# A change to a kernel

A Trainium2 kernel in raw Bass. Each change is traced through the code before it is run; then its result is given, and at the end why.

## The inputs

From the reference program:

~~~python
D_MODEL = 1024
BATCH = 1
SEQ = 512
DEPTH = 2
N_MIXERS = 2
N_META = 16
N_HEADS = 8
HEAD_DIM = D_MODEL // (2 * N_HEADS)
V_DIM = 2 * HEAD_DIM
CONV_WIDTH = 3
CONV_GROUPS = 8
D_FF = 4 * D_MODEL
Q_BLOCK = 128
RMS_EPS = 1e-6
N_ATTN_LAYERS = (DEPTH + 1) // 2
N_CONV_LAYERS = DEPTH // 2
DEPTH_2 = 1
CHUNK = 64
D_MIX = D_MODEL
D_POOL = D_MIX // 2
POOL_WINDOWS = (2, 4, 8, 16)
N_POOL_GROUPS = len(POOL_WINDOWS)
POOL_GROUP = D_POOL // N_POOL_GROUPS
D_RWKV = D_MIX - D_POOL
RWKV_HEAD = 64
N_RWKV_HEADS = D_RWKV // RWKV_HEAD
DECAY_LORA = 64
AAA_LORA = 64
D_SHIFT = 3 * D_RWKV + DECAY_LORA + AAA_LORA
D_IN = 2 * D_POOL + D_SHIFT + D_RWKV
NORM_EPS = 1e-6
GN_EPS = 64e-5
_drawn_inputs = setup_inputs
def setup_inputs(seed=0):
    out = dict(first_inputs(seed))
    for name, value in second_inputs(seed + 1).items():
        if name != "x":
            out[name + "_2"] = value
    return out
def setup_inputs(seed=0):
    import zlib
    import numpy as np
    out = dict(_drawn_inputs(seed))
    spreads = {}
    factors = {'pool_scale_2': 7.931,
     'a0_2': 6.386,
     'k_k_2': 21.71,
     'k_a_2': 3.415,
     'gn_gain_2': 6.109,
     'gn_bias_2': 28.195}
    for name, (base, spread) in spreads.items():
        noise = np.random.default_rng([zlib.crc32(name.encode()), seed]).standard_normal(out[name].shape)
        drawn = base * np.exp(spread * noise) if base else spread * noise
        out[name] = __import__('jax').numpy.asarray(drawn.astype(out[name].dtype))
    for name, factor in factors.items():
        out[name] = (out[name] * factor).astype(out[name].dtype)
    return out
~~~

## The kernel

This version passes the check below. Parts that the changes do not touch are left out, as marked.

~~~python
from contextlib import ExitStack
import math
import numpy as np
import concourse.bass as bass
from concourse import mybir
F32 = mybir.dt.float32
F32R = mybir.dt.float32r
ACT = mybir.ActivationFunctionType
ALU = mybir.AluOpType
P = 128
D = 1024
KT = D // P
META, SEQ = 16, 512
TOK = META + SEQ
HEADS = 8
CW = 3
FF_CHUNKS = 4
EPS = 1e-6
LAM_INIT = 0.8 - 0.6 * math.exp(-0.3 * 0)
MASKED = -1e32
ALL = (0, TOK)
NEED = (META - (CW - 1), TOK)
OUT = (META, TOK)
SPLIT = META + SEQ // 2
BANK = 512
V_NORM, V_SUBLN, V_CONV, V_LAM = 0, 64, 65, 89
V_N2 = V_LAM + 256
V_POOL, V_MU = V_N2 + 8, V_N2 + 12
V_W0 = V_MU + 13
V_A0, V_KK, V_KA, V_RK, V_GG, V_GB, V_FG = (V_W0 + 4 * i for i in range(1, 8))
V_END = V_FG + 8
C_IDENT, C_ONES, C_DIST = 0, P, 2 * P
C_BLK = C_DIST + TOK
C_MDL, C_MR, C_ME, C_MD = C_BLK + P, C_BLK + 2 * P, C_BLK + 2 * P + 64, C_BLK + 3 * P
C_RESET = C_MD + 64
C_PFIX = C_RESET + SEQ
C_END = C_PFIX + 4 * 16
HD = 64
CH = 64
SUB = 16
NCH = SEQ // CH
PAIRS = 4
GN_EPS = 64e-5
DECAY = math.exp(-0.5)
# ... lines 45 to 51 stand in the diff
O2_EARLY = OPEN * (KT - 1)
def where(cols):
    a, b = cols
    off = BANK - SPLIT
    return [(a, SPLIT, a + off, BANK), (SPLIT, b, BANK, b + off)], slice(a + off, b + off)
def part(cols, half=None):
    return where(cols)[0] if half is None else [where(cols)[0][half]]
def block_part(cols, half=None):
    if cols[1] - cols[0] > BANK:
        return part(cols, half)
    mid = BANK + SPLIT - cols[0]
    return [[(*cols, BANK, 2 * BANK)], [(cols[0], SPLIT, BANK, mid)], [(SPLIT, cols[1], mid, 2 * BANK)]][
        0 if half is None else half + 1]
def block_slice(cols):
    p = block_part(cols)
    return slice(p[0][2], p[-1][3])
def tokens(cols, half=None, off=0):
    p = part(cols, half)
    return slice(p[0][0] - off, p[-1][1] - off)
def x_base(fill):
    return 0 if fill == 0 else KT + 2 * KT * (fill - 1)
def sq_base(s):
    return x_base(s // 2)
def stat_count(s, half=None):
    return 1 if s == 0 else 2 * s + (half or 0)
HELD = 4
BESIDE, ALONE = (4, 5), (0, 1, 2, 3, 6, 7)
LAST_ORDER = (0, 1, 2, 4, 3, 6, 5, 7)
POST_SQ, POST_ADD = KT + HELD, KT + HELD - 2
def half_square(j, half):
    return j + 1 + (HELD if half else 0)
def half_added(j, half):
    return j + 1 + (HELD - 1 if half else 0)
def held(cols, j, half):
    w = cols[1] - cols[0]
    first = SPLIT - cols[0]
    if half is None:
        return [(j, 0, 0, w)] if w <= BANK else [(j, 0, 0, first), ((6, 7, 4, 5)[j], 0, first, w)]
    if half == 0:
        return [(j, 0, 0, first)]
    return [(j, first, first, w)] if w <= BANK else [((6, 7, 4, 5)[j], 0, first, w)]
def program(nc, xT, vecs, consts, mats, weights, out):
    NBLK = weights.shape[0]
    with ExitStack() as whole:
        def sb(name, shape, dt=F32, ctx=whole):
            return ctx.enter_context(nc.sbuf_tensor(name, shape, dt))
        def sem(name):
            return whole.enter_context(nc.semaphore(name))
        hres = sb("hres", [P, KT, TOK])
        vec = sb("vec", [P, V_END])
        con = sb("con", [P, C_END])
        raw = sb("raw", [P, 2, D])
        whi = sb("whi", [P, 4, D], F32R)
        wlo = sb("wlo", [P, 4, D], F32R)
        sq = sb("sq", [P, 2, TOK])
        acc = sb("acc", [P, TOK])
        rms = sb("rms", [P, TOK])
        rstd = sb("rstd", [P, 2, TOK])
        t1 = sb("t1", [P, 2, TOK])
        eps_t = sb("eps_t", [P, 2])
        warm = sb("warm", [P, 1])
        mat = sb("mat", [P, 2 * SEQ])
        first = ExitStack()
        xh = sb("xh", [P, KT, TOK], F32R, first)
        xl = sb("xl", [P, KT, TOK], F32R, first)
        NW = NEED[1] - NEED[0]
        ah = [sb("ah0", [P, KT, NW], F32R, first)]
        al = [sb("al0", [P, KT, NW], F32R, first)]
        with ExitStack() as attn:
            qT, kT, vT = (sb(n, [P, 2, TOK], F32, attn) for n in ("qT", "kT", "vT"))
            o_all = sb("o_all", [P, 2, 5, P], F32, attn)
            biasT = sb("biasT", [P, 2, TOK], F32, attn)
            negs = sb("negs", [P, 2, 2, TOK], F32, attn)
            prob = sb("prob", [P, 2, 2, TOK], F32, attn)
            aT = sb("aT", [P, 2, 5, P], F32, attn)
            vtok = sb("vtok", [P, 2, 5, P], F32, attn)
            o_sc = sb("o_sc", [P, 2, 5, P], F32, attn)
            o_sq = sb("o_sq", [P, P], F32, attn)
            nmax = sb("nmax", [P, 2, 40], F32, attn)
            den = sb("den", [P, 2, 40], F32, attn)
# ... lines 132 to 139 left out
        with ExitStack() as mlp:
            ah.append(sb("ah1", [P, KT, NW], F32R, mlp))
            al.append(sb("al1", [P, KT, NW], F32R, mlp))
# ... lines 143 to 164 left out
        BK = sb("BK", [P, PAIRS, NCH, 2, CH], F32, second)
        bonus = sb("bonus", [P, PAIRS, SEQ], F32, second)
        g_end = sb("g_end", [P, PAIRS, NCH], F32, second)
# ... lines 168 to 221 left out
        ROW = [slice(0, HD), slice(HD, P)]
        B_IN2, B_O2 = 192, 217
        ident = con[:, C_IDENT:C_IDENT + P]
        ones = con[:, C_ONES:C_ONES + P]
        def gain(layer, n, k):
            if layer == 2:
                return col(V_N2, k)
            c = V_NORM + (layer * 4 + n) * KT + k
            return vec[:, c:c + 1]
        B_QKV, B_AO = 0, 24
        B_MLP = [32, 128]
        B_CI, B_CO = 96, 120
        UP = [0, 8, 24, 40]
        DOWN = [16, 32, 48, 56]
        def blocks(eng, b0, n, body):
            lead = 4 if b0 == 0 else 0
            for j in range(lead):
                body(b0 + j, j, (b0 + j) % 4)
            if n - lead >= 8:
                with eng.Fori(0, (n - lead) // 4) as i:
                    for u in range(4):
                        body(i * 4 + (b0 + lead + u), i * 4 + (lead + u), (b0 + u) % 4)
                lead += (n - lead) // 4 * 4
            for j in range(lead, n):
                body(b0 + j, j, (b0 + j) % 4)
        def squared_tile(c, j, s4):
            return sq[:, s4 % 2] if c == 0 and j in (2, 3) else t1[:, s4 % 2]
        def first_square(k):
            return negs[:, k // 2, k % 2] if k < 4 else (kT, vT)[k // 2 - 2][:, k % 2]
        def tile(buf, j, cols):
            if isinstance(j, int):
                return buf[:, j, cols]
            return buf[:, bass.ds(j, 1), cols]
        def queries(i):
            return (0, META) if i == 0 else (META + P * (i - 1), P)
        def span(i):
            return META + P * i
        def score_start(i):
            return BANK - span(i) // 2 if span(i) > BANK else BANK
        TURNS = 3 * HEADS + 3
        def tiles(s):
            h, r = divmod(s - 2, 3)
            if not 0 <= h < HEADS:
                return []
            return [5 * h + i for i in ((0, 1), (2, 3), (4,))[r]]
        def qkv_acc(s):
            return G[s % 2 if s < 3 else 0]
        def meta_bank(i):
            return (PV, P) if i == 4 else (PO, 3 * P)
        def turned_head(s):
            h = HEADS - 1 if s == TURNS - 1 else (s - 7) // 3
            return h if (s % 3 == 1 and 0 <= h < HEADS - 1) or s == TURNS - 1 else None
        Z_SLOT = [0] + [i + p for p in range(PAIRS) for i in (1, 5, 9)]
        def feature_step(j):
            p, i = divmod(j - 2, 5)
            return (p, i) if j >= 2 and p < PAIRS else (None, None)
        START = [("gram", 0), ("gram", 1), ("lm", 0), ("lm", 1)]
        CHAIN = [("u", 0)] + [(n, c + d) for c in range(NCH - 1) for n, d in (("s", 0), ("u", 1))]
        TAIL = CHAIN + [("y", 0), ("mu", 0), ("sq", 0), ("var", 0), ("sd", 0)] + [("norm", i) for i in range(7)]
        MIXES = {"ht1": 0, "z10": 1, "z11": 2, "z20": 3}
        CLOSING = ("norm1", "norm2", "norm3")
        LATE = ('norm4', 'norm5', 'norm6')
        PERIOD = ("u0 D20 D21 D40 norm4 D41 s0 turn0 u1 norm5 D80 y20 D81 s1 norm6 y21 y30 u2 bk0 y31 s2 u3 "
                  "y40 s3 u4 y41 td0 s4 td1 u5 ht0 s5 ht1 u6 z10 z11 s6 z20 z21 u7 z30 z31 y0 gram0 q0 mu0 "
                  "sq0 gram1 lm0 pt0 var0 lm1 sd0 norm0 norm1 norm2 norm3").split()
        def woven():
            tails = {n + str(g): (n, g) for n, g in TAIL}
            starts = {n + str(g): (n, g) for n, g in START}
            steps = [(system_, 0, *t) for t in START]
            for p in range(PAIRS):
                for word in PERIOD:
                    if word in tails:
                        q = p - 2 if word in LATE else p - 1
                        if q >= 0 and not (p == PAIRS - 1 and word in CLOSING):
                            steps.append((tail_, q, *tails[word]))
                    elif word in starts:
                        if p + 1 < PAIRS:
                            steps.append((system_, p + 1, *starts[word]))
                    else:
                        steps.append((system_, p, word[:-1], int(word[-1])))
# ... lines 302 to 315 stand in the diff
        system_, tail_, mix_, out_ = range(4)
        STEPS, ENDS = woven()
        def alpha(p, x, c):
            return z[ROW[x], 1 + p, 1 + CH * c:1 + CH * c + CH]
        def rcv(p, x, c):
            return z[ROW[x], 5 + p, 1 + CH * c:1 + CH * c + CH]
        def state(p, c):
            return z[:, 9 + p, 1 + CH * c:1 + CH * c + CH]
        block = whole.enter_context(nc.Block())
        @block.sync
        def _(sp):
            def load_rows(k):
                sp.dma_start(hres[:, k], xT[k * P:(k + 1) * P, :]).then_inc(h_loaded[k], 16)
            def load_first(b):
                sp.dma_start(raw[:, b], weights[b]).then_inc(w_loaded[b], 16)
            sp.dma_start(vec[:, 0:V_SUBLN], vecs[:, 0:V_SUBLN]).then_inc(vec_loaded, 16)
            load_rows(0)
            load_first(0)
            sp.dma_start(con[:, 0:C_DIST], consts[:, 0:C_DIST]).then_inc(con_loaded, 16)
            for k in range(1, KT):
                load_rows(k)
            load_first(1)
            sp.dma_start(vec[:, V_SUBLN:], vecs[:, V_SUBLN:]).then_inc(vec2_loaded, 16)
            sp.dma_start(con[:, C_DIST:C_BLK], consts[:, C_DIST:C_BLK]).then_inc(dist_loaded, 16)
            sp.dma_start(con[:, C_BLK:], consts[:, C_BLK:]).then_inc(con2_loaded, 16)
            sp.dma_start(mat[:], mats).then_inc(mat_loaded, 16)
            def load(b, j, s):
                if isinstance(b, int) and b < 2:
                    return
                sp.wait_ge(lo_ready, b - 1)
                src = weights[b] if isinstance(b, int) else weights[bass.ds(b, 1)].rearrange("b p n -> p (b n)")
                sp.dma_start(raw[:, s % 2], src).then_inc(w_loaded[s % 2], 16)
            blocks(sp, 0, NBLK, load)
            for k in LAST_ORDER:
                if k in BESIDE:
                    sp.wait_ge(S("beside_ready"), BESIDE.index(k) + 1)
                else:
                    sp.wait_ge(S("out_ready"), ALONE.index(k) + 1)
                sp.dma_start(out[k * P:(k + 1) * P, :], hres[:, k, META:]).then_inc(stored, 16)
            sp.wait_ge(stored, 16 * KT)
        @block.gpsimd
        def _(pool):
            def low(b, j, s):
                pool.wait_ge(hi_ready, b + 1)
                if not isinstance(b, int) or b >= 4:
                    pool.wait_ge(block_done, b - 3)
                nc.gpsimd.tensor_tensor(wlo[:, s], raw[:, s % 2], whi[:, s].bitcast(F32), ALU.subtract)\
                    .then_inc(lo_ready, 1)
            pool.wait_ge(lo_ready, 2)
            low(2, 2, 2)
            low(3, 3, 3)
            done = 4
            for b in (B_MLP[0], B_CI, B_MLP[1], B_IN2):
                blocks(pool, done, b - done, low)
                done = b + HELD
            blocks(pool, done, B_O2 + 3 - done, low)
            pool.wait_ge(tile_out, B_IN2 + 17)
            pool.wait_ge(S("BK_ready"), 4 * PAIRS)
            pool.wait_ge(S("pads_set"), 3)
            pool.wait_ge(con2_loaded, 16)
            n = 0
            for g, w in enumerate(POOL_W):
                src = zu[:, g]
                for i in range(g + 1):
                    dst = t1[:, i % 2]
                    sh = 1 << i
                    if n:
                        pool.wait_ge(S("pool_step"), n)
                    nc.gpsimd.tensor_tensor(dst[:, PAD:], src[:, PAD:], src[:, PAD - sh:PAD + SEQ - sh], ALU.add)\
                        .then_inc(S("pool_step"), 1)
                    src = dst
                    n += 1
                mean = (Gt, Gi, cs, Gp)[g]
                fix = con[:, C_PFIX + 16 * g:C_PFIX + 16 * g + 16]
                pool.wait_ge(S("pool_step"), n)
                nc.gpsimd.tensor_tensor(src[:, PAD:PAD + 16], src[:, PAD:PAD + 16], fix, ALU.mult)\
                    .then_inc(S("pool_step"), 1)
                pool.wait_ge(S("pool_step"), n + 1)
                nc.gpsimd.tensor_scalar(mean[:], src[:, PAD:], 1.0 / w, None, ALU.mult).then_inc(S("pool_step"), 1)
                pool.wait_ge(S("pool_step"), n + 2)
# ... lines 396 to 403 left out
        def _(act):
# ... lines 405 to 665 left out
            def system(p, name, g):
# ... lines 667 to 690 left out
                elif name == "pt":
# ... lines 692 to 709 left out
            for steps in (STEPS, ENDS):
                for kind, n, name, g in steps:
                    if kind == system_:
                        system(n, name, g)
                        if n == PAIRS - 1 and name in ("z2", "q", "pt"):
                            last_high({"z2": g, "q": 2, "pt": 3}[name])
                    elif kind == tail_:
                        tail(n, name, g)
                        if n == PAIRS - 2 and name == "sd":
                            last_high(4)
                            last_high(5)
                        elif n == PAIRS - 2 and (name, g) == ("norm", 6):
# ... lines 722 to 739 left out
        def _(dve):
# ... lines 741 to 775 left out
            def last_tiles(i, b0, cols, before, norm, pre):
# ... lines 777 to 785 left out
                def scaled(k, half):
                    o = tokens(cols, half, cols[0])
                    nc.vector.scalar_tensor_tensor(m[:, k, o], m[:, k, o], gain(*norm, k), rstd[:, s % 2, tokens(cols, half)],
# ... lines 789 to 1025 left out
            for j in range(25):
# ... lines 1027 to 1041 left out
                if i == 2 and p or j == 4 + 5 * PAIRS:
# ... lines 1043 to 1092 left out
            def system(p, name, k):
# ... lines 1094 to 1108 left out
                        nc.vector.tensor_tensor(ET[r, HALF[k], :], gram[r, :, 0:CH], mask(C_ME)[r], ALU.mult)\
                            .then_inc(S("gram_out"), 1)
                elif name == "lm":
                    dve.wait_ge(S("lm_ready"), n2)
                    nc.vector.tensor_tensor(Dm[:, HALF[k]], chunks(bank(4 + k)[:, 0:4 * CH]), mask(C_MD), ALU.mult)\
                        .then_inc(S("D_out"), 1)
                elif name == "turn":
                    dve.wait_ge(S("gram_out"), 12 * (p + 1))
                    for x in range(2):
                        r = ROW[x]
                        eye = con[r, C_IDENT + HD * x:C_IDENT + HD * x + HD].unsqueeze(1).to_broadcast([HD, NCH, CH])
                        nc.vector.tensor_tensor(Ya[r], DL[x][r], eye, ALU.add).then_inc(S("y1_out"), 1)
                elif name == "y2":
                    dve.wait_ge(S("y1_out"), 2 * (p + 1))
                    add_out("y2_ready", Yb[:, HALF[k]], Ya, "D_out", "y2_out")
                elif name == "y3":
                    add_out("y3_ready", Ya[:, HALF[k]], Yb, "y2_out", "y3_out")
                elif name == "y4":
                    add_out("y4_ready", Yb[:, HALF[k]], Ya, "y3_out", "y4_out")
                elif name == "z1":
                    add_out("z1_ready", Ya[:, HALF[k]], Yb, "y4_out", "z1_out")
                elif name == "z2":
                    add_out("z2_ready", Zb[:, HALF[k]], Yb, "y4_out", "z2_out")
                elif name == "z3":
                    add_out("z3_ready", Ya[:, HALF[k]], Yb, "y4_out", "z3_out")
            def tail(p, name, c):
                U = UV[p % 2]
                if name == "u":
                    if c == 0:
                        dve.wait_ge(S("q_out"), p + 1)
                        for x in range(2):
                            nc.vector.tensor_copy(U[x][ROW[x], 0, :], BK[ROW[x], p, 0, 0, :]).then_inc(S("u_out"), 1)
                        return
                    if c < NCH - 1:
                        dve.wait_ge(S("s_out"), (NCH - 1) * p + c)
                        nc.vector.tensor_scalar(Sg[:], state(p, c), g_end[:, p, c:c + 1], None, ALU.mult)\
                            .then_inc(S("sg_out"), 1)
                    dve.wait_ge(S("u_ready"), (NCH - 1) * p + c)
                    for x in range(2):
                        nc.vector.tensor_tensor(U[x][ROW[x], c, :], bank(6)[ROW[x], 0:CH], BK[ROW[x], p, c, 0, :], ALU.add)\
                            .then_inc(S("u_out"), 1)
                elif name == "s":
                    end = g_end[:, p, c:c + 1]
                    dve.wait_ge(S("s_ready"), (NCH - 1) * p + c + 1)
                    if c == 0:
                        nc.vector.tensor_scalar(state(p, 1), bank(6)[:, CH:2 * CH], end, None, ALU.mult)\
                            .then_inc(S("s_out"), 1)
                    else:
                        dve.wait_ge(S("sg_out"), (NCH - 2) * p + c)
                        nc.vector.scalar_tensor_tensor(state(p, c + 1), bank(6)[:, CH:2 * CH], end, Sg[:], ALU.mult, ALU.add)\
                            .then_inc(S("s_out"), 1)
                elif name == "mu":
                    dve.wait_ge(S("yt_out"), p + 1)
                    dve.wait_ge(S("mu_ready"), p + 1)
                    nc.vector.scalar_tensor_tensor(gn_c, bank(7), -1.0 / HD, gn_y, ALU.mult, ALU.add)\
                        .then_inc(S("yc_ready"), 1)
                elif name == "norm":
                    if c < 4:
                        if c == 0:
                            dve.wait_ge(S("sd_ready"), p + 1)
                        q = slice(P * c, P * c + P)
                        nc.vector.reciprocal(gn_y[:, q], gn_sd[:, q]).then_inc(S("rs_ready"), 1)
                    elif c == 4:
                        dve.wait_ge(S("rs_ready"), 4 * (p + 1))
                        nc.vector.scalar_tensor_tensor(gn_c, gn_c, col(V_GG, p), gn_y, ALU.mult, ALU.mult)\
                            .then_inc(S("yn_ready"), 1)
                    elif c == 5:
                        dve.wait_ge(S("yn_ready"), p + 1)
                        nc.vector.scalar_tensor_tensor(gn_c, gn_c, col(V_GB, p), bonus[:, p], ALU.add, ALU.add)\
                            .then_inc(S("yw_ready"), 1)
                    else:
                        dve.wait_ge(S("yw_ready"), p + 1)
                        dve.wait_ge(S("gate_ready"), 5 + p)
                        nc.vector.tensor_tensor(z[:, 5 + p, 1:], gn_c, gate[:, 4 + p], ALU.mult).then_inc(S("yb_ready"), 1)
            def last_low(k):
                src = zu[:, k, PAD:] if k < 4 else z[:, 1 + k, 1:]
                dve.wait_ge(x_hi, x_base(5) + k + 1)
                nc.vector.tensor_tensor(x2l[:, k, :], src, x2h[:, k, :].bitcast(F32), ALU.subtract)\
                    .then_inc(x_ready, 1)
            for steps in (STEPS, ENDS):
# ... lines 1189 to 1196 stand in the diff
                            last_low(2)
# ... lines 1198 to 1204 stand in the diff
                        dve.wait_ge(S("gate_ready"), n + 1)
                        nc.vector.scalar_tensor_tensor(zu[:, n, PAD:], bank(6 + n % 2), col(V_POOL, n), gate[:, n], ALU.mult,
                                                       ALU.mult).then_inc(S("ya_ready"), 1)
            last_low(KT - 1)
            for j in range(KT):
                if j < OPEN:
                    dve.wait_ge(S("sum_ready"), j + 1)
                else:
                    dve.wait_ge(block_done, B_O2 + j + 1)
                nc.vector.tensor_tensor(hres[:, j, META:], bank(j), hres[:, j, META:], ALU.add).then_inc(tile_out, 1)
                if j >= 1:
                    add_square(4, j - 1, OUT)
            dve.wait_ge(rms_ready, stat_count(9))
            nc.vector.reciprocal(rstd[:, 1, 0:4], rms[:, 0:4]).then_inc(rstd_ready, 1)
            dve.wait_ge(S("rstd_spread"), 1)
            for k in ALONE:
                nc.vector.scalar_tensor_tensor(hres[:, k, META:], hres[:, k, META:], col(V_FG, k), G[0][:, BANK:], ALU.mult,
                                               ALU.mult).then_inc(S("out_ready"), 1)
        @block.tensor
        def _(pe):
            def first_sums(g):
                pe.wait_ge(sq_ready, 2 * g + 2)
                pe.wait_ge(odd_ready, 2 * g + 2)
                for t0, t1_, p0, p1 in part(ALL):
                    for r in range(4):
                        last = nc.tensor.matmul(ST[32 * r:32 * r + 32, p0:p1], ones[:, 0:32], first_square(4 * g + r)[:, t0:t1_],
                                                start=g == 0, stop=g == 1, skip_group_check=True)
                last.then_inc(sq_used, 4)
            def four_sums(s, g, cols, half):
                if g == 0:
                    pe.wait_ge(rms_ready, stat_count(s - 1, half))
                (_, _, p0, p1), = part(cols, half)
                pe.wait_ge(sq_ready, sq_base(s) - KT // 2 + KT * half + 4 * g + 4)
                for r in range(4):
                    k = 4 * g + r
                    last = nc.tensor.matmul(ST[32 * r:32 * r + 32, p0:p1], ones[:, 0:32], squared_row(k, cols, half),
                                            start=g == 0, stop=g == 1, skip_group_check=True)
                last.then_inc(sq_used, 4)
            def joined(s, cols, half):
                (_, _, p0, p1), = part(cols, half)
                pe.wait_ge(sums_out, s + half)
                nc.tensor.matmul(ST[:, p0:p1], ones, t1[:, half, 0:p1 - p0], start=True, stop=True).then_inc(sum_joined, 1)
            def post_stat(s, cols, half=None):
                off = cols[0]
                i = (s - 1) // 2
                pe.wait_ge(rms_ready, stat_count(s - 1, 1 if half is None else half))
                pe.wait_ge(psq_added, POST_ADD * i + half_added(KT - 2, half))
                for t0, t1_, p0, p1 in part(cols, half):
                    nc.tensor.matmul(ST[:, p0:p1], ones, acc[:, t0 - off:t1_ - off], start=True, stop=False,
                                     skip_group_check=True)
                pe.wait_ge(psq_ready, POST_SQ * i + half_square(KT - 1, half))
                for t0, t1_, p0, p1 in part(cols, half):
                    last = nc.tensor.matmul(ST[:, p0:p1], ones, sq[:, 1, t0 - off:t1_ - off], start=False, stop=True,
                                            skip_group_check=True)
                last.then_inc(post_sum, 1)
            last_of = [None]
            def some(to, w, ks, hi, lo, off, pieces, qs=range(3)):
                for k in ks:
                    ws = slice(k * P, k * P + P)
                    for q in qs:
                        wt, xt = ((whi, hi), (whi, lo), (wlo, hi))[q]
                        for t0, t1_, p0, p1 in pieces:
                            last_of[0] = nc.tensor.matmul(to[:, p0:p1], wt[:, w, ws], xt[:, k, t0 - off:t1_ - off],
                                                          start=k == 0 and q == 0, stop=k == KT - 1 and q == 2)
            def keep_busy(place, n):
                for _ in range(n):
                    nc.tensor.matmul(place[:, 0:P], ident, ones, start=True, stop=True)
            def begin(b, fifth=False):
                pe.wait_ge(hi_ready if fifth else lo_ready, b + 1)
                if not isinstance(b, int) or b >= 2:
                    pe.wait_ge(tile_out, b - (2 if fifth else 1))
            def first_blocks(i, b0, hi, lo, cols):
                s = 2 * i + 2
                off = META if hi is x2h else 0
                def rows(j, ks, half, qs=range(3)):
                    (g, p0, o0, o1), = held(cols, j, half)
                    some(bank(g), j, ks, hi, lo, off, [(cols[0] + o0, cols[0] + o1, p0, p0 + o1 - o0)], qs)
                def start(j):
                    pe.wait_ge(lo_ready, b0 + j + 1)
                    pe.wait_ge(tile_out, b0 + j - 3)
# ... lines 1285 to 1581 left out
            for j in range(25):
# ... lines 1583 to 1607 left out
                if i == 1 and p or j == 3 + 5 * PAIRS:
# ... lines 1609 to 1628 left out
            def system(p, name, g):
# ... lines 1630 to 1634 left out
                if name == "gram":
                    if p == 0 and g == 0:
                        pe.wait_ge(S("BK_ready"), 4 * PAIRS)
# ... lines 1638 to 1650 left out
                elif name == "turn":
                    pe.wait_ge(S("gram_out"), 12 * p + 12)
                    pe.wait_ge(S("bonus_ready"), PAIRS)
# ... lines 1654 to 1660 left out
                elif name == "D2":
                    if p == 0 and g == 0:
                        pe.wait_ge(S("bonus_ready"), PAIRS)
# ... lines 1664 to 1710 left out
                elif name in ("z1", "z2", "z3"):
                    need, src = {"z1": ("ht_out", Yb), "z2": ("z1_out", Ya), "z3": ("z2_out", Zb)}[name]
# ... lines 1713 to 1720 left out
                elif name == "pt":
# ... lines 1722 to 1764 left out
            def last_tile(i):
# ... lines 1766 to 1770 left out
                if (o, k) == (0, 0):
                    pe.wait_ge(S("q_out"), PAIRS)
                    pe.wait_ge(S("pt_out"), PAIRS)
                if (o, k) == (OPEN, 0):
                    pe.wait_ge(S("sd_ready"), PAIRS)
# ... lines 1776 to 1782 left out
            for steps in (STEPS, ENDS):
                for kind, n, name, g in steps:
                    if kind == system_:
                        system(n, name, g)
                    elif kind == tail_:
# ... lines 1788 to 1796 left out
            for i in range(O2_EARLY, KT * KT):
# ... lines 1798 to 1815 left out
def kernel(**inputs):
# ... lines 1817 to 1854 left out
    w += [w2[[20, *(i + p for p in range(PAIRS) for i in (12, 8, 16)), *range(0, 8), *range(21, 25)]]]
# ... lines 1856 to 1861 left out
    for name, v in (("xT", xT), ("vecs", vecs), ("consts", consts), ("mats", mats), ("weights", weights)):
        arrays[name + "_dram"] = v
        args.append(nc.dram_tensor(name + "_dram", v.shape, F32, kind="ExternalInput").ap())
    args.append(nc.dram_tensor("out_dram", (D, SEQ), F32, kind="ExternalOutput").ap())
# ... lines 1866 to 1868 left out
~~~

## The check

Each version is built for the chip and then run in the instruction-level simulator with its race detector on. The run must end, and the outputs must be finite and agree with the reference within bounds. A version can fail by a data race, a semaphore race, a deadlock, NaN or inf, wrong values, a read of memory that it has not written, or a refusal by the build. The simulator fills memory that was never written with NaN and refuses most reads of bytes that still belong to an earlier tile.

## Change 1, to the kernel above

~~~diff
--- before.py
+++ after.py
@@ -45,7 +45,7 @@
 POOL_W = (2, 4, 8, 16)
 PAD = 16
 OPEN = 6
-LEAD = 3
+LEAD = 4
 O2_TILES = [(o, k) for o in range(LEAD) for k in range(KT - 2)] + [(o, KT - 2) for o in range(LEAD)]
 O2_TILES += [(o, k) for o in range(LEAD, OPEN + 1) for k in range(KT - 1)] + [(o, KT - 1) for o in range(OPEN + 1)]
 O2_TILES += [(KT - 1, k) for k in range(KT)]
@@ -302,14 +302,15 @@
                     if p == 0 and word in MIXES:
                         steps.append((mix_, MIXES[word], "mix", 0))
             other = []
+            closing = {0: 1, 1: 2, 3: 3, 5: 4, 7: 5, 9: 6}
             for i, t in enumerate(TAIL):
                 other.append((tail_, PAIRS - 1, *t))
-                if i % 2 == 0 and i // 2 < 6:
-                    other.append((tail_, PAIRS - 2, "norm", 1 + i // 2))
+                if i in closing:
+                    other.append((tail_, PAIRS - 2, "norm", closing[i]))
             ends, n = [], 0
             for i, t in enumerate(other):
                 ends.append(t)
-                more = min(n + (1 if i < 26 else 2), O2_EARLY)
+                more = min(n + (4 if i == 0 else 1 if i < len(other) - 5 else 2), O2_EARLY)
                 ends += [(out_, j, "out", 0) for j in range(n, more)]
                 n = more
             return steps, ends + [(out_, j, "out", 0) for j in range(n, O2_EARLY)]
@@ -1189,8 +1190,11 @@
                 for kind, n, name, g in steps:
                     if kind == system_:
                         system(n, name, g)
-                        if n == PAIRS - 1 and name in ("z3", "pt"):
-                            last_low(g if name == "z3" else 3)
+                        if n == PAIRS - 1 and name == "q":
+                            last_low(0)
+                            last_low(1)
+                        elif n == PAIRS - 1 and name == "pt":
+                            last_low(3)
                     elif kind == tail_:
                         tail(n, name, g)
                         if n == PAIRS - 2 and name == "mu":
@@ -1198,7 +1202,7 @@
                         elif n == PAIRS - 2 and (name, g) == ("norm", 0):
                             last_low(4)
                             last_low(5)
-                        elif n == PAIRS - 1 and (name, g) == ("s", 5):
+                        elif n == PAIRS - 1 and (name, g) == ("s", 4):
                             last_low(6)
                     elif kind == mix_:
                         dve.wait_ge(S("mix_ready"), n + 1)
~~~

### Trace

1. The hunks in order.
- Hunk 1: `LEAD` goes from 3 to 4. This reorders `O2_TILES`, the (o, k) tiles of the last projection.
- Hunk 2: `closing` moves the pair-2 steps norm1..norm6 within `ENDS`. The count of out tiles per step becomes 4 at i == 0, then 1, then 2 over the last five. Touched: gn_y, gn_c, z, and the semaphores rs_ready, yn_ready, yw_ready, yb_ready.
- Hunk 3: on VectorE, `last_low(0)` and `last_low(1)` move from the z3 steps to the q step. Touched: x2l, x_hi, x_ready.
- Hunk 4: on VectorE, `last_low(6)` moves from step ("s", 5) of pair 3 to step ("s", 4). Touched: z row 7, x2h, x2l, x_hi, x_ready.

2. Hunk 1, the list. KT = 8, OPEN = 6, and `O2_EARLY = OPEN * (KT - 1)` = 42.
- Before: 3·6 + 3 = 21 tiles, then o = 3, 4, 5 with 7 tiles each, which makes 42.
- After: 4·6 + 4 = 28, then o = 4, 5 with 7 each, which makes 42.

In both cases the early set is o = 0..5, k = 0..6. The tile (OPEN, 0) with its `sd_ready` wait stays outside, and (0, 0) is still first with its `q_out` and `pt_out` waits. No tile is lost or doubled. Whether the slots holding the weights allow o = 3 this early depends on `last_tile` and the ACT weight steps, and those deciding lines are left out.

On the Pool queue, `blocks(pool, done, B_O2 + 3 - done, low)` ends with the last projection's first three low blocks, before the pooling work. Its fourth low block waits for the pooling, which is early work awaiting `BK_ready`, `pads_set` and `tile_out`. Nothing printed makes that wait on the endings.

3. Hunk 2, the order of `other`. CHAIN has 15 entries: TAIL index 0 is u0, 1 s0, 2 u1, 3 s1, 4 u2, 5 s2, 6 u3, 7 s3, 8 u4, 9 s4, 10 u5, 11 s5, 12 u6, 13 s6, 14 u7. Then come y, mu, sq, var, sd at 15..19 and norm0..norm6 at 20..26.
- Before, norm1..norm6 of pair 2 followed indices 0, 2, 4, 6, 8, 10. So norm6 came right after u5, and s5 (index 11) came next.
- After, with `{0: 1, 1: 2, 3: 3, 5: 4, 7: 5, 9: 6}`, the list is u0 n1 s0 n2 u1 s1 n3 u2 s2 n4 u3 s3 n5 u4 s4 n6 u5 s5 ...

The step norm6 is appended after s4: `other.append((tail_, PAIRS - 1, *t))` comes first, and the `if i in closing` append second.

Could pair 2's norm6 also run in STEPS? `LATE` words take q = p - 2, and p reaches 3, so q reaches 1. The steps norm4..norm6 of pair 2 therefore occur only in ENDS.

4. Hunk 2, the pair-2 values. Step norm4 waits `rs_ready` ≥ 4·3 = 12. norm0 gives the 9th increment, and norm1..norm3 give 10, 11, 12; all precede norm4 in the new order. norm5 waits `yn_ready` ≥ 3 and norm6 waits `yw_ready` ≥ 3, each raised by the preceding norm step. Pair 3's mu, which rewrites gn_c, comes at TAIL index 16, well after. This part is consistent.

5. Hunk 2, the out count. `other` has 27 + 6 = 33 entries. The sum is 4 at i = 0, 27 over i = 1..27, and 10 over i = 28..32, so 41; the final comprehension adds the 42nd. The first tile with k = 6 is list index 24, emitted behind entry 21 (y0), which stands after s4 and n6 in the order. The PE placement is therefore sensible.

6. Hunk 3. Is the order of x_ready increments kept? For pair 3, PERIOD runs z30 z31 y0 gram0 q0 mu0 ... pt0 ... sd0 norm0. Before, the lows came as 0, 1 (z3), 2 (mu of pair 2), 3 (pt), 4 and 5 (norm0). After, they come as 0, 1 (q), 2 (mu), 3, 4, 5, which is the same sequence.

Each waits `x_hi` ≥ `x_base(5)` + k + 1, with x_base(5) = 8 + 16·4 = 72, so 73 and 74 for k = 0, 1. ACT issues `last_high` for z2 with g = 0, 1, before q. These waits are met, and the moved reads of zu rows 0 and 1 happen later than they did, with no printed writer between. Where x2l lies in memory is left out.

7. Hunk 4. Is row 6 ready when `last_low(6)` runs at s4? `src = ... z[:, 1 + k, 1:]` with k = 6 is z row 7. Its final writer is `tensor_tensor(z[:, 5 + p, 1:], gn_c, gate[:, 4 + p], ALU.mult).then_inc(S("yb_ready"), 1)` with p = 2, which is norm6 of pair 2.

On the VectorE stream the new order is:
- `tail(3, "s", 4)`;
- then, under `(name, g) == ("s", 4)`, `last_low(6)`;
- then the next list entry, norm6 of pair 2.

So `last_low(6)` precedes the writer of its own source. Before the change, s5 followed norm6, so the order was right. Had hunk 2 placed norm6 ahead of s4, the move would match; it places it just behind.

8. What does `last_low(6)` do there? Its first instruction is `dve.wait_ge(x_hi, x_base(5) + k + 1)`, which is x_hi ≥ 79. The highs 0..5 bring x_hi to 78: z2 gives 0 and 1, q gives 2, pt gives 3, sd of pair 2 gives 4 and 5. The 79th is the high part of row 6. ACT's printed branch for it is `elif n == PAIRS - 2 and (name, g) == ("norm", 6):`; its body is left out.

That high part reads z row 7 into x2h[:, 6], so ACT needs norm6's result from VectorE. Any wait that orders that read must rest, directly or through another engine's wait, on a VectorE increment at or after norm6 (`yb_ready` = 3). VectorE's queue is in order and is stopped at x_hi ≥ 79, ahead of norm6. ACT then waits for yb_ready, VectorE waits for x_hi, and neither moves.

9. Could x_hi reach 79 otherwise? The count is cumulative, and `last_high` for row 7 belongs to pair 3's ending, later still. If ACT had no wait on norm6, it would read z row 7 unordered with its write, which the race detector would not have allowed in the version that passes. The wait therefore exists, whatever its exact line. PE and SP then also stall: the k = 6 tiles and every store lie behind.

10. Weighing. Hunks 1 to 3 trace clean as far as printed, apart from the unseen weight-slot lines, and a fault there would most likely be a stall too. Hunk 4 against hunk 2 is a cycle certain on every schedule: VectorE at s4 waits for x_hi 79, ACT's high part of row 6 waits for norm6, and norm6 stands behind that wait on VectorE. The forecast is that the run never ends, and the simulator stops with a deadlock.

Verdict before the run: it deadlocks (chance of passing: 3 in 100).

### Result

The version deadlocked.

~~~text
DeadlockException: Deadlock detected!
simulate(): machine quiescent with 44 timeline(s) still parked — deadlock:
  core 0 I-118: parked on SemWait { wait: SyncWait { sync_type: semaphore, id: 162, ant_name: Some("out_ready"), wait_mode: sem_ge_imm, wait_value: Some(1), wait_reg: None }, receive_overhead_ns: 0 }
  core 0 I-17840: parked on SemWait { wait: SyncWait { sync_type: semaphore, id: 246, ant_name: Some("u_out"), wait_mode: sem_ge_imm, wait_value: Some(60), wait_reg: None }, receive_overhead_ns: 29 }
  core 0 I-2965: parked on SemWait { wait: SyncWait { sync_type: semaphore, id: 213, ant_name: Some("yb_ready"), wait_mode: sem_ge_imm, wait_value: Some(3), wait_reg: None }, receive_overhead_ns: 8 }
[cut]
~~~

## Trying a fix

Steps 7 and 8 found this. The wait `yb_ready` ≥ 3 is for norm6 of pair 2, which VectorE issues behind `last_low(6)`; `u_out` ≥ 60 is 48 + 12, so it needs u5 of pair 3, also behind it. The low part must follow norm6.

~~~diff
--- before.py
+++ after.py
@@ -1203,5 +1203,5 @@
                             last_low(4)
                             last_low(5)
-                        elif n == PAIRS - 1 and (name, g) == ("s", 4):
+                        elif n == PAIRS - 1 and (name, g) == ("u", 5):
                             last_low(6)
                     elif kind == mix_:
~~~

VectorE now runs s4, norm6, u5, `last_low(6)`, s5. Norm6 raises `yb_ready` to 3 before the wait for `x_hi` ≥ 79, so the high part can be made, and the low part still stands one step earlier than in the passing kernel. The order of `x_ready` is kept. The remaining risk is in the left-out bank and weight waits of the reordered tiles. The wait for u5 stands behind 20 out tiles, two of them with o = 3, which speaks against an early stall there. Chance of passing: 87 in 100.

The patched version passed the check.

The run confirms that the build ends with right values once `last_low(6)` follows norm6; no chip ran it. The patch cures the fault and gives up only the anchor at s4, by one step, u5. `8: 6` in `closing` is another place that would put norm6 first. That the wait for u5 "stands behind 20 out tiles" guesses at PE's left-out steps. Hunks 1 to 3 passed together, beside the moved call; none of them was run alone.

## Why change 1 failed

The rule that decides: on an in-order queue, a wait must not stand ahead of the instruction that another engine needs before it can raise the awaited semaphore. It comes from the code's order, with the Trainium skill's page "PSUM — Partial Sum Buffer", by which VectorE's queue is strict FIFO. Before the change, `("s", 5)` protected these lines, since s5 followed norm6. A chip would hang too, because the cycle lies in the program's order (not run).

The trace in hindsight. The forecast was right. Steps 7 and 8 decided it, and they hold. Steps 8 and 9 inferred from ACT's left-out body that it waits for norm6; the message supports that. Step 2's doubt about weight slots for o = 3 and step 6's about where x2l lies could not be settled by this failure; the patched version keeps both changes, and the check raised nothing there.

To carry over. When steps of an in-order queue are re-interleaved or a call that waits is re-anchored, list the new order and check that each wait still stands behind the instruction on its own queue that the other engine needs before it can raise the semaphore.
